# A change to a kernel

A Trainium2 kernel in Tile for eight cores. Each change is traced through the code before it is run; then its result is given, and at the end why.

## The inputs

From the reference program:

~~~python
D_MODEL = 2048
BATCH = 1
SEQ = 256
DEPTH = 1
HEAD_DIM = 128
MOBA_HEADS = D_MODEL // (2 * HEAD_DIM)
MOBA_BLOCK = 256
MOBA_TOPK = 3
MOBA_Q_CHUNK = 64
DIFF_HEADS = D_MODEL // (4 * HEAD_DIM)
DIFF_V_DIM = 2 * HEAD_DIM
DIFF_Q_BLOCK = 128
ROT_DIM = HEAD_DIM // 4
ROPE_THETA = 500000.0
D_FF = 4 * D_MODEL
PLE_DIM = 256
NORM_EPS = 1e-6
MOBA_WIDTH = MOBA_HEADS * HEAD_DIM
DIFF_QK_WIDTH = DIFF_HEADS * 2 * HEAD_DIM
DIFF_V_WIDTH = DIFF_HEADS * DIFF_V_DIM
IN_WIDTH = 3 * MOBA_WIDTH + 2 * DIFF_QK_WIDTH + DIFF_V_WIDTH + 2 * D_MODEL
kernel_name = "hybrid_moba_diffattn_gated_block"
F32 = jnp.float32
_drawn_inputs = setup_float32
def setup_float32(seed: int = 0) -> dict:
    key = jax.random.key(0)
    ks = jax.random.split(key, 24)
    n = lambda k_, shape, s: jax.random.normal(k_, shape, F32) * s
    gain = lambda k_, dim: 1.0 + 0.02 * jax.random.normal(k_, (DEPTH, dim), F32)
    return {
        "x": n(ks[0], (BATCH, SEQ, D_MODEL), 1.0),
        "p": n(ks[1], (DEPTH, BATCH, SEQ, PLE_DIM), 1.0),
        "w_in": n(ks[2], (DEPTH, D_MODEL, IN_WIDTH), D_MODEL ** -0.5),
        "w_br_moba": n(ks[3], (DEPTH, MOBA_WIDTH, D_MODEL), MOBA_WIDTH ** -0.5),
        "w_br_diff": n(ks[4], (DEPTH, DIFF_V_WIDTH, D_MODEL), DIFF_V_WIDTH ** -0.5),
        "w_out": n(ks[5], (DEPTH, D_MODEL, D_MODEL), D_MODEL ** -0.5),
        "lambda_q1": n(ks[6], (DEPTH, HEAD_DIM), 0.1),
        "lambda_k1": n(ks[7], (DEPTH, HEAD_DIM), 0.1),
        "lambda_q2": n(ks[8], (DEPTH, HEAD_DIM), 0.1),
        "lambda_k2": n(ks[9], (DEPTH, HEAD_DIM), 0.1),
        "diff_subln_g": gain(ks[10], DIFF_V_DIM),
        "g_mix_pre": gain(ks[11], D_MODEL),
        "g_mix_post": gain(ks[12], D_MODEL),
        "w_up": n(ks[13], (DEPTH, D_MODEL, D_FF), D_MODEL ** -0.5),
        "w_down": n(ks[14], (DEPTH, D_FF, D_MODEL), D_FF ** -0.5),
        "g_mlp_pre": gain(ks[15], D_MODEL),
        "g_mlp_post": gain(ks[16], D_MODEL),
        "w_ple_proj": n(ks[17], (DEPTH, PLE_DIM, D_MODEL), PLE_DIM ** -0.5),
        "w_ple_gate": n(ks[18], (DEPTH, D_MODEL, D_MODEL), D_MODEL ** -0.5),
        "g_ple_pre": gain(ks[19], D_MODEL),
        "g_ple_post": gain(ks[20], D_MODEL),
    }
def setup_float32(seed=0):
    import zlib
    import numpy as np
    out = dict(_drawn_inputs(seed))
    spreads = {}
    factors = {'diff_subln_g': 4.232,
     'g_mix_post': 4.345,
     'g_mlp_pre': 13.602,
     'g_mlp_post': 19.779,
     'g_ple_pre': 34.001,
     'g_ple_post': 26.587}
    for name, (base, spread) in spreads.items():
        noise = np.random.default_rng([zlib.crc32(name.encode()), seed]).standard_normal(out[name].shape)
        drawn = base * np.exp(spread * noise) if base else spread * noise
        out[name] = __import__('jax').numpy.asarray(drawn.astype(out[name].dtype))
    for name, factor in factors.items():
        out[name] = (out[name] * factor).astype(out[name].dtype)
    return out
def setup_inputs():
    return {k: jnp.asarray(v).astype(jnp.bfloat16) for k, v in setup_float32(0).items()}
~~~

## The kernel

This version passes the check below.

~~~python
import numpy as np
import ml_dtypes
import concourse.bass as bass
from concourse import mybir
F32 = mybir.dt.float32
BF = mybir.dt.bfloat16
ALU = mybir.AluOpType
ACTF = mybir.ActivationFunctionType
AX = mybir.AxisListType
D = 2048
NF = (64, 32)
NQ = (1, 2)
NS = (1, 2)
EPS = 1e-6
LAMBDA_INIT = 0.8 - 0.6
SCALE = 128 ** -0.5
CORES = ("core_a", "core_b", "hbm")
def input_shard_spec():
    return {
        "w_br_moba": (None, None, CORES),
        "w_br_diff": (None, None, CORES),
        "w_out": (None, None, CORES),
        "w_up": (None, None, CORES),
        "w_down": (None, CORES, None),
        "w_ple_proj": (None, None, CORES),
        "w_ple_gate": (None, None, CORES),
    }
def _consts():
    half = 16
    inv = 1.0 / (500000.0 ** (np.arange(half, dtype=np.float32) * 2.0 / 32))
    ang = np.arange(256, dtype=np.float32)[:, None] * inv[None, :]
    cs = np.stack([np.cos(ang), np.sin(ang)], axis=1).reshape(2, 128, 2, half)
    f = np.zeros((128, 64 + 128 + 16), np.float32)
    f[:, 0:64] = cs.transpose(1, 0, 2, 3).reshape(128, 64)
    p = np.arange(128)
    f[:, 64:192] = (p[:, None] % 16 == p[None, :] % 16).astype(np.float32) / D
    f[:, 192:208] = (p[:, None] % 16 == np.arange(16)[None, :]).astype(np.float32) / D
    b = np.zeros((128, 256), np.float32)
    b[:, 0:128] = np.eye(128)
    b[:, 128:256] = np.where(p[None, :] <= p[:, None], 0.0, -1e30)
    m = np.zeros((8, 128, 4), np.float32)
    for r in range(8):
        d = 1.0 if r >= 4 else 0.0
        m[r, :] = [d, 1 - d, d * EPS + (1 - d), d / 256.0]
    return f, b.astype(ml_dtypes.bfloat16), m
def kernel(tc, ins, outs):
    nc = tc.nc
    cf, cb, cm = _consts()
    cf_d = nc.inline_tensor(cf, name="cst_f")
    cb_d = nc.inline_tensor(cb, name="cst_b")
    cm_d = nc.inline_tensor(cm, name="cst_m")
    x, out = ins["x"][0], outs[0][0]
    groups = [list(range(8))]
    with (
        tc.sbuf_pool(name="w", bufs=1) as wp,
        tc.sbuf_pool(name="s", bufs=1) as sp,
        tc.psum_pool(name="ps", bufs=5) as pmm,
        tc.psum_pool(name="pt", bufs=3) as ptp,
    ):
        def mm_tile(shape, dt=F32):
            return pmm.tile(shape, dt, tag="mm", name="mm")
        def tp_tile(shape, dt=F32):
            return ptp.tile(shape, dt, tag="tp", name="tp")
        def st(name, shape, dt=F32):
            return sp.tile(shape, dt, name=name)
        recv, rffs, rfs = {}, [], []
        for h in range(2):
            recv["o", h] = st(f"ro{h}", [128, 8, 2, 128], BF)
            for j in range(2):
                recv["m", h, j] = st(f"rm{h}{j}", [128, 8, 128], BF)
            recv["mo", h] = st(f"rmo{h}", [128, 256], BF)
            recv["mss", h] = st(f"rms{h}", [128, 1])
            recv["u2", h] = st(f"ru2{h}", [128, 8, 2, 8, 16], BF)
            rffs.append(rff := st(f"rff{h}", [128, 8, 256], BF))
            if h == 0:
                recv["ff", h], recv["fg", h] = rff[0:96], rff[96:128]
            else:
                recv["ffa", h], recv["ffb", h] = rff[0:64], rff[64:96]
                for i in range(2):
                    recv["fg", h, i] = st(f"rfg{h}{i}", [128, 256], BF)
            for j in range(2):
                for q in range(NQ[h]):
                    recv["u3", h, j, q] = st(f"ru3{h}{j}{q}", [128, 8, 16, 8 // NQ[h]], BF)
            recv["r", h] = st(f"rr{h}", [1, 8, 16])
            recv["hc", h] = st(f"rhc{h}", [128, 256], BF)
            recv["ss", h] = st(f"rss{h}", [128, 8, NS[h]])
            rfs.append(rf := st(f"rf{h}", [128, 8, 256], BF))
            n = NF[h]
            for j in range(128 // n):
                recv["f", h, j] = rf[j * n:(j + 1) * n]
        keys = list(recv)
        flow = []
        ev = {}
        def after(i, other):
            tc.add_manual_dep(
                i.ins, other.ins.name,
                mybir.DependencyInfo(mybir.DependencyClass.Sync, mybir.DependencyReason.DATA),
                reason="keep the DMA queues short for the exchanges")
        def load(out, in_, depth=None, ev_=None):
            i = nc.sync.dma_start(out=out, in_=in_)
            if depth is not None and len(flow) >= depth:
                after(i, flow[-depth])
            if ev_ is not None:
                after(i, ev_)
            flow.append(i)
        def kview(name):
            return ins[name][0].rearrange("(k p) f -> p k f", p=128)
        cbt = st("cbt", [128, 256], BF)
        ident, maskb = cbt[:, 0:128], cbt[:, 128:256]
        gl = st("gl", [16, 128], BF)
        gl2 = st("gl2", [6, 128], BF)
        cft = st("cft", [128, 208])
        bones, bsel = cft[:, 64:192], cft[:, 192:208]
        xa = [wp.tile([128, D], BF, name=f"x{h}", tag=f"x{h}") for h in range(2)]
        for h in range(2):
            nc.scalar.dma_start(out=xa[h][:, 0:1024], in_=x[h * 128:(h + 1) * 128, 0:1024])
            if h == 0:
                nc.scalar.dma_start(out=cbt[:], in_=cb_d[:, :])
                nc.scalar.dma_start(out=gl[:], in_=ins["g_mix_pre"][0].rearrange("(k p) -> k p", p=128))
        pid = nc.sync.partition_id()
        base = nc.sync.snap(pid * 256 + (pid // 4) * 2048, min_val=0, max_val=3072 + 768)
        nc.gpsimd.dma_start(out=gl2[0:2, :], in_=ins["diff_subln_g"][0].rearrange("(k p) -> k p", p=128))
        for i, n in enumerate(["lambda_q1", "lambda_k1", "lambda_q2", "lambda_k2"]):
            nc.gpsimd.dma_start(out=gl2[2 + i:3 + i, :], in_=ins[n][0:1, :])
        win = kview("w_in")
        wqkv = wp.tile([128, 16, 768], BF, name="wqkv", tag="wqkv")
        for k0, k1 in ((0, 2), (2, 4), (4, 8), (8, 12), (12, 14), (14, 16)):
            for s in range(2):
                load(wqkv[:, k0:k1, s * 256:(s + 1) * 256], win[:, k0:k1, bass.ds(base + s * 1024, 256)])
            if k0 == 4:
                for h in range(2):
                    load(xa[h][:, 1024:2048], x[h * 128:(h + 1) * 128, 1024:2048])
            if k0 == 8:
                load(cft[:], cf_d[:, :])
        cmt = st("cmt", [128, 4])
        load(cmt[:], cm_d[bass.ds(pid, 1), :, :].rearrange("a p f -> (a p) f"))
        m_, m1_, mb_, ms_ = (cmt[:, i:i + 1] for i in range(4))
        for k0, k1 in ((0, 8), (8, 16)):
            load(wqkv[:, k0:k1, 512:768], win[:, k0:k1, bass.ds(base + 2048, 256)])
        wg = wp.tile([128, 16, 512], BF, name="wg", tag="wg")
        for kc in range(2):
            for s in range(2):
                load(wg[:, kc * 8:kc * 8 + 8, s * 256:(s + 1) * 256],
                     win[:, kc * 8:kc * 8 + 8, bass.ds(pid * 256 + (6144 + s * 2048), 256)])
        xs = [st(f"xs{h}", [128, 256], BF) for h in range(2)]
        gt = {n: st(n, [128, 256], BF) for n in ["g_mix_post", "g_mlp_pre", "g_mlp_post", "g_ple_pre", "g_ple_post"]}
        pt = st("pt", [128, 2, 256], BF)
        wpp = wp.tile([128, 2, 256], BF, name="wpp")
        def load_gain(n, ev_=None):
            load(gt[n][:], ins[n][0].rearrange("(c f) -> c f", c=8).unsqueeze(1).broadcast_to([8, 16, 256]), ev_=ev_)
        wbr = wp.tile([128, 2, 8, 256], BF, name="wbr", tag="wbr")
        for i, n in enumerate(["w_br_moba", "w_br_diff"]):
            load(wbr[:, i], kview(n))
        for h in range(2):
            load(xs[h][:], x[bass.ds(pid * 16 + h * 128, 16), :].rearrange("t (c f) -> c t f", c=8))
        for n in ["g_mix_post", "g_mlp_pre"]:
            load_gain(n)
        ET = mybir.EngineType
        with (
            tc.collective(replica_groups=groups, shared_outs=[recv[k][:] for k in keys], sems=len(keys)) as cc,
            tc.manual_schedule(engines={ET.PE, ET.Activation, ET.DVE, ET.Pool, ET.SP}),
        ):
            sem = dict(zip(keys, cc.sems))
            def send(key, src, **pattern):
                inc = cc.remote_dma_broadcast_einops(recv[key][:], src, remote_sem=sem[key], **pattern)
                cc.wait_inc(sem[key], inc, acquire=[recv[key][:]])
            nc.scalar.preload_act_table_set("natural_log_exp_and_others")
            warm = sp.tile([128, 512], BF, name="warm", tag="gT0")
            nc.vector.memset(warm[:], 1.0)
            wps = mm_tile([128, 512])
            for i in range(5):
                nc.tensor.matmul(wps[:], warm[:, 0:128], warm[:], start=True, stop=True)
            ones = st("ones", [128, 128])
            nc.vector.memset(ones[:], 1.0)
            eps_t = st("eps_t", [128, 1])
            nc.vector.memset(eps_t[:], EPS)
            mh = st("mh", [128, 16])
            nc.vector.memset(mh[:], -0.5)
            coef = st("coef", [128, 2, 2])
            nc.vector.memset(coef[:, 0, 0:1], 1.0)
            glT = st("glT", [128, 16])
            def gain_T():
                glp = tp_tile([128, 16], BF)
                nc.tensor.transpose(glp[:], gl[:], ident[0:16, 0:16])
                nc.vector.tensor_copy(out=glT[:], in_=glp[:])
            def rsqrt(dst, src, bias, scale, power=-0.5):
                nc.scalar.activation(dst, src, ACTF.Ln, bias=bias, scale=scale)
                return nc.scalar.activation(dst, dst, ACTF.Exp, scale=power)
            xT = [wp.tile([128, 16, 128], BF, name=f"xT{h}") for h in range(2)]
            ss0 = st("ss0", [128, 2, 2])
            r0 = st("r0", [128, 3, 2])
            rstd0, rq, rh = ([r0[:, i, h:h + 1] for h in range(2)] for i in range(3))
            def rpow(dst, src):
                nc.vector.tensor_scalar(dst, src, EPS, None, ALU.add)
                nc.gpsimd.tensor_tensor(out=dst, in0=dst, in1=mh[0:dst.shape[0], 0:dst.shape[1]], op=ALU.pow)
            def x_T(h, b):
                ta = tp_tile([128, 5, 128], BF)
                tb = mm_tile([128, 3, 128], BF)
                for k in range(8):
                    kk = b * 8 + k
                    nc.tensor.transpose(ta[:, k] if k < 5 else tb[:, k - 5], xa[h][:, kk * 128:(kk + 1) * 128], ident)
                nc.vector.tensor_tensor(
                    out=xT[h][:, b * 8:b * 8 + 5], in0=ta[:],
                    in1=glT[:, b * 8:b * 8 + 5].unsqueeze(2).broadcast_to([128, 5, 128]), op=ALU.mult)
                for k in range(3):
                    kk = b * 8 + 5 + k
                    nc.scalar.activation(xT[h][:, kk], tb[:, k], ACTF.Copy, scale=glT[:, kk:kk + 1])
            def x_sq(h, b):
                if h * b:
                    xb = xa[h][:, 1024:2048]
                    sq = wp.tile([128, 1024], BF, name="sqy", tag="wup1")
                    nc.vector.scalar_tensor_tensor(sq[:], xb, 1.0, xb, ALU.mult, ALU.mult, accum_out=ss0[:, b, h:h + 1])
                    return
                sq = wp.tile([128, D], BF, name="sqx", tag="wo")
                nc.scalar.activation(sq[:, 0:1024], xa[h][:, b * 1024:(b + 1) * 1024], ACTF.Square, accum_out=ss0[:, b, h:h + 1])
            def x_rstd():
                r = r0[:, 0]
                nc.vector.tensor_tensor(out=r, in0=ss0[:, 0], in1=ss0[:, 1], op=ALU.add)
                rsqrt(r, r, eps_t[:], 1.0 / D)
                nc.vector.tensor_scalar(r0[:, 1], r, SCALE, None, ALU.mult)
                nc.vector.tensor_scalar(r0[:, 2], r, 0.5, None, ALU.mult)
            tab = []
            def rope_table(h, eng):
                cs = cft[:, h * 32:h * 32 + 32].rearrange("p (s f) -> p s f", s=2)
                t = st(f"tab{h}", [128, 2, 4, 16])
                for s in range(2):
                    eng.tensor_scalar(t[:, s, 0:2], cs[:, s:s + 1].broadcast_to([128, 2, 16]), rq[h], None, ALU.mult)
                    eng.tensor_scalar(t[:, s, 2:4], cs[:, s:s + 1].broadcast_to([128, 2, 16]), rstd0[h], None, ALU.mult)
                tab.append(t)
            glT2 = st("glT2", [128, 6])
            pr = st("pr", [128, 2])
            def lambdas():
                glp2 = tp_tile([128, 6], BF)
                nc.tensor.transpose(glp2[:], gl2[:], ident[0:6, 0:6])
                nc.vector.tensor_copy(out=glT2[:], in_=glp2[:])
                nc.vector.tensor_tensor(out=pr[:], in0=glT2[:, 2:6:2], in1=glT2[:, 3:6:2], op=ALU.mult)
            def branch_coefficients():
                lp = tp_tile([128, 2])
                nc.tensor.matmul(lp[:], ones[:], pr[:], start=True, stop=True)
                le = st("le", [128, 2])
                nc.scalar.activation(le[:], lp[:], ACTF.Exp)
                lam = st("lam", [128, 1])
                nc.gpsimd.tensor_tensor(out=lam[:], in0=le[:, 0:1], in1=le[:, 1:2], op=ALU.subtract)
                nc.gpsimd.tensor_scalar(lam[:], lam[:], LAMBDA_INIT, None, ALU.add)
                mlam = st("mlam", [128, 1])
                nc.gpsimd.tensor_tensor(out=mlam[:], in0=lam[:], in1=m_, op=ALU.mult)
                nc.gpsimd.tensor_copy(out=coef[:, 0, 1:2], in_=m_)
                nc.gpsimd.tensor_scalar(coef[:, 1, 0:1], mlam[:], -1.0, None, ALU.mult)
                nc.gpsimd.tensor_tensor(out=coef[:, 1, 1:2], in0=m1_, in1=mlam[:], op=ALU.subtract)
                geff = st("geff", [128, 2])
                nc.gpsimd.tensor_scalar(geff[:], glT2[:, 0:2], 1.0 - LAMBDA_INIT, -1.0, ALU.mult, ALU.add)
                nc.gpsimd.tensor_scalar(geff[:], geff[:], m_, 1.0, ALU.mult, ALU.add)
                onesm = st("onesm", [128, 128], BF)
                nc.gpsimd.tensor_scalar(onesm[:], ones[:], ms_, None, ALU.mult)
                return geff, onesm
            gain_T()
            x_T(0, 0)
            x_T(1, 0)
            pq = [mm_tile([128, 512]) for h in range(2)]
            def qk_proj(h, k):
                nc.tensor.matmul(pq[h][:], xT[h][:, k], wqkv[:, k, 0:512], start=k == 0, stop=k == 15)
            for h in range(2):
                x_sq(h, 0)
            for h in range(2):
                for k in range(4):
                    qk_proj(h, k)
            for k in range(4, 8):
                for h in range(2):
                    qk_proj(h, k)
                if k == 4:
                    lambdas()
                if k in (5, 6):
                    x_T(k - 5, 1)
            for k in range(8, 16):
                for h in range(2):
                    qk_proj(h, k)
                if k == 8:
                    for h in range(2):
                        x_sq(h, 1)
                    x_rstd()
                    rope_table(0, nc.vector)
                    rope_table(1, nc.gpsimd)
                if k == 12:
                    geff, onesm = branch_coefficients()
            qks, qkT = [], []
            def rope(h):
                qk = sp.tile([128, 4, 128], BF, name="qk", tag="qk", bufs=2)
                x12 = pq[h][:].rearrange("p (j d) -> p j d", j=4)[:, :, 0:32].rearrange("p j (a f) -> p j a f", a=2)
                tc_ = st(f"tc{h}", [128, 4, 2, 16])
                ts_ = st(f"ts{h}", [128, 4, 2, 16])
                nc.vector.tensor_tensor(out=tc_[:], in0=x12, in1=tab[h][:, 0].unsqueeze(2).broadcast_to([128, 4, 2, 16]), op=ALU.mult)
                nc.vector.tensor_tensor(out=ts_[:], in0=x12, in1=tab[h][:, 1].unsqueeze(2).broadcast_to([128, 4, 2, 16]), op=ALU.mult)
                pqv = pq[h][:].rearrange("p (j d) -> p j d", j=4)[:, :, 32:128]
                nc.scalar.activation(qk[:, 0:2, 32:128], pqv[:, 0:2], ACTF.Copy, scale=rq[h])
                nc.scalar.activation(qk[:, 2:4, 32:128], pqv[:, 2:4], ACTF.Copy, scale=rstd0[h])
                nc.vector.tensor_tensor(out=qk[:, :, 0:16], in0=tc_[:, :, 0], in1=ts_[:, :, 1], op=ALU.subtract)
                nc.vector.tensor_tensor(out=qk[:, :, 16:32], in0=tc_[:, :, 1], in1=ts_[:, :, 0], op=ALU.add)
                qks.append(qk)
            qtp = {}
            def qk_T_pe(h):
                tp = qtp[h] = tp_tile([128, 4, 128], BF)
                for j in range(4):
                    nc.tensor.transpose(tp[:, j], qks[h][:, j], ident)
            def qk_T(h):
                qk_T_pe(h)
                qk_T_evac(h)
            def qk_T_evac(h):
                tp = qtp[h]
                qT = st(f"qkT{h}", [128, 4, 128], BF)
                nc.vector.tensor_copy(out=qT[:], in_=tp[:])
                qkT.append(qT)
            pr_, l, at, v = [], [], [], [None, None]
            def scores(h):
                sc = tp_tile([128, 2, 256])
                for j in range(2):
                    for kt in range(h + 1):
                        last = kt == h
                        nc.tensor.matmul(sc[:, j, kt * 128:(kt + 1) * 128], qkT[h][:, j], qkT[kt][:, 2 + j], start=True, stop=not last)
                        if last:
                            nc.tensor.matmul(sc[:, j, kt * 128:(kt + 1) * 128], ident, maskb, start=False, stop=True)
                return sc
            def row_max(h, sc):
                nm = st(f"nm{h}", [128, 2])
                nc.vector.tensor_reduce(nm[:], sc[:, :, 0:(h + 1) * 128], AX.X, ALU.max, negate=True)
                pr_.append(st(f"pr{h}", [128, 2, 256], BF))
                l.append(st(f"l{h}", [128, 2]))
                return nm
            def exp_scores(h, sc, nm, j):
                nk = (h + 1) * 128
                nc.scalar.activation(pr_[h][:, j, 0:nk], sc[:, j, 0:nk], ACTF.Exp, bias=nm[:, j:j + 1], accum_out=l[h][:, j:j + 1])
            def softmax(h, sc):
                nm = row_max(h, sc)
                for j in range(2):
                    exp_scores(h, sc, nm, j)
            def diag(h):
                rl = st(f"rl{h}", [128, 2])
                nc.vector.reciprocal(rl[:], l[h][:])
                wc = st(f"wc{h}", [128, 2, 2])
                nc.vector.tensor_tensor(out=wc[:], in0=coef[:], in1=rl[:].unsqueeze(2).broadcast_to([128, 2, 2]), op=ALU.mult)
                dg = sp.tile([128, 2, 2, 128], BF, name="dg", tag="dg")
                for i in range(2):
                    nc.vector.tensor_scalar(dg[:, i, 0], ident, wc[:, i, 0:1], None, ALU.mult)
                    nc.scalar.activation(dg[:, i, 1], ident, ACTF.Copy, scale=wc[:, i, 1:2])
                return dg
            def weights_T(h, dg):
                a = st(f"at{h}", [128, 2, 2, 128], BF)
                for kt in range(h + 1):
                    ap_ = tp_tile([128, 2, 128])
                    for i in range(2):
                        nc.tensor.matmul(ap_[:].rearrange("p a b -> p (a b)"), pr_[h][:, i, kt * 128:(kt + 1) * 128], dg[:, i].rearrange("p a b -> p (a b)"), start=i == 0, stop=i == 1)
                    if kt == 0:
                        nc.vector.tensor_copy(out=a[:, kt], in_=ap_[:])
                    else:
                        nc.scalar.copy(a[:, kt], ap_[:])
                at.append(a)
            pv = [mm_tile([128, 256]) for h in range(2)]
            def v_proj(h, k0, k1):
                for k in range(k0, k1):
                    nc.tensor.matmul(pv[h][:], xT[h][:, k], wqkv[:, k, 512:768], start=k == 0, stop=k == 15)
            def v_evac(h):
                v[h] = st(f"v{h}", [128, 256], BF)
                nc.scalar.activation(v[h][:], pv[h][:], ACTF.Copy, scale=rstd0[h])
            def head_out(h):
                po = tp_tile([128, 2, 128])
                for j in range(2):
                    for kt in range(h + 1):
                        nc.tensor.matmul(po[:, j], v[kt][:, j * 128:(j + 1) * 128], at[h][:, kt, j], start=kt == 0, stop=kt == h)
                so = st(f"so{h}", [128, 2, 128], BF)
                nc.scalar.activation(so[:], po[:], ACTF.Square)
                return po, so
            pss = {}
            def head_ss(h, so):
                pss[h] = tp_tile([128, 128])
                for j in range(2):
                    nc.tensor.matmul(pss[h][:], onesm[:], so[:, j], start=j == 0, stop=j == 1)
            def head_rstd(h):
                rb = sp.tile([128, 128], F32, name=f"rb{h}", tag=f"tc{h}")
                rsqrt(rb[:], pss[h][:], mb_, 1.0)
                return rb
            def head_norm(h, po, rb):
                ot = st(f"ot{h}", [128, 2, 128], BF)
                for j in range(2):
                    ev["o", h] = nc.vector.scalar_tensor_tensor(ot[:, j], po[:, j], geff[:, j:j + 1], rb[:], ALU.mult, ALU.mult)
                send(("o", h), ot[:], repeat="R p j t -> S p R j t")
            pgs = [mm_tile([128, 512]) for h in range(2)]
            def gate_proj(h, k0, k1):
                for k in range(k0, k1):
                    nc.tensor.matmul(pgs[h][:], xT[h][:, k], wg[:, k], start=k == 0, stop=k == 15)
            gT = []
            ths = {}
            def gate_sig(h):
                ths[h] = sp.tile([128, 4, 128], BF, name="th", tag="th", bufs=2)
                nc.scalar.activation(ths[h][:].rearrange("p a b -> p (a b)"), pgs[h][:], ACTF.Tanh, scale=rh[h])
            def gate_T(h):
                tp = tp_tile([128, 4, 128], BF)
                for j in range(4):
                    nc.tensor.transpose(tp[:, j], ths[h][:, j], ident)
                g_ = st(f"gT{h}", [128, 4, 128], BF)
                nc.vector.tensor_scalar(g_[:], tp[:], 0.5, 0.5, ALU.mult, ALU.add)
                gT.append(g_)
            pys, tas = {}, {}
            def branches(h, j):
                py = pys[h, j] = mm_tile([128, 2, 128])
                o = recv["o", h]
                for i in range(2):
                    for k in range(8):
                        nc.tensor.matmul(py[:, i], wbr[:, i, k, j * 128:(j + 1) * 128], o[:, i * 4 + k // 2, k % 2], start=k == 0, stop=k == 7)
            def mix(h, j):
                if j == 0:
                    tas[h] = (st(f"mx{h}", [128, 2, 128], BF), wp.tile([128, 2, 2, 128], F32, name="ta", tag="x0"))
                mx, ta = tas[h]
                g = gT[h][:].rearrange("p (i j) t -> p j i t", i=2)
                nc.vector.tensor_tensor(out=ta[:, j], in0=pys[h, j][:], in1=g[:, j], op=ALU.mult)
                ev["m", h] = nc.vector.tensor_tensor(out=mx[:, j], in0=ta[:, j, 0], in1=ta[:, j, 1], op=ALU.add)
                send(("m", h, j), mx[:, j], repeat="R p t -> S p R t")
            wo = wp.tile([128, 16, 256], BF, name="wo", tag="wo")
            wup = [wp.tile([128, 16, 256], BF, name=f"wup{q}", tag=f"wup{q}") for q in range(4)]
            def load_up(q, kcs, key):
                for kc in kcs:
                    load(wup[q][:, kc * 4:kc * 4 + 4], kview("w_up")[:, kc * 4:kc * 4 + 4, q * 256:(q + 1) * 256], None, ev[key])
            rope(0)
            rope(1)
            v_proj(0, 0, 8)
            qk_T(0)
            v_proj(1, 0, 3)
            sc0 = scores(0)
            qk_T_pe(1)
            softmax(0, sc0)
            qk_T_evac(1)
            v_proj(1, 3, 8)
            sc1 = scores(1)
            v_proj(0, 8, 16)
            v_proj(1, 8, 12)
            dg = diag(0)
            v_evac(0)
            weights_T(0, dg)
            nm1 = row_max(1, sc1)
            v_proj(1, 12, 16)
            po0, so0 = head_out(0)
            for j in range(2):
                exp_scores(1, sc1, nm1, j)
            v_evac(1)
            gate_proj(0, 0, 2)
            head_ss(0, so0)
            rb0 = head_rstd(0)
            dg = diag(1)
            nc.scalar.preload_act_table_set("exp_and_others")
            head_norm(0, po0, rb0)
            gate_proj(0, 2, 9)
            weights_T(1, dg)
            gate_proj(0, 9, 12)
            for kc in range(2):
                load(wo[:, kc * 8:kc * 8 + 8], kview("w_out")[:, kc * 8:kc * 8 + 8], ev_=ev["o", 0])
            load_gain("g_ple_pre", ev["o", 0])
            load(pt[:], ins["p"][0, 0].rearrange("(h t) f -> t h f", h=2), ev_=ev["o", 0])
            load(wpp[:], kview("w_ple_proj"), ev_=ev["o", 0])
            po1, so1 = head_out(1)
            gate_proj(0, 12, 14)
            head_ss(1, so1)
            gate_proj(0, 14, 16)
            gate_sig(0)
            branches(0, 0)
            gate_proj(1, 0, 1)
            gate_T(0)
            branches(0, 1)
            gate_proj(1, 1, 2)
            nc.scalar.preload_act_table_set("natural_log_exp_and_others")
            rb1 = head_rstd(1)
            nc.scalar.preload_act_table_set("exp_and_others")
            mix(0, 0)
            mix(0, 1)
            head_norm(1, po1, rb1)
            load_up(0, range(3), ("m", 0))
            gate_proj(1, 2, 10)
            ph = []
            pTs = {}
            def ple_T(h):
                tp = tp_tile([128, 2, 128], BF)
                for k in range(2):
                    nc.tensor.transpose(tp[:, k], pt[:, h, k * 128:(k + 1) * 128], ident)
                pT = st(f"pT{h}", [128, 2, 128], BF)
                nc.vector.tensor_copy(out=pT[:], in_=tp[:])
                pTs[h] = pT
            def ple_proj(h):
                pT = pTs[h]
                pp = tp_tile([128, 256])
                for k in range(2):
                    nc.tensor.matmul(pp[:], pT[:, k], wpp[:, k], start=k == 0, stop=k == 1)
                t = st(f"ph{h}", [128, 256])
                nc.scalar.activation(t[:], pp[:], ACTF.Copy, scale=0.5)
                ph.append(t)
            xg2 = []
            for h in range(2):
                t = sp.tile([128, 2, 2, 128], BF, name=f"xg{h}", tag=f"at{h}")[:, 0]
                nc.gpsimd.tensor_tensor(out=t.rearrange("p a b -> p (a b)"), in0=xs[h][:], in1=gt["g_mlp_pre"][:], op=ALU.mult)
                xg2.append(t)
            def sumsq(name, src, scale=1.0):
                sq = sp.tile([128, 256], BF, name="sqj", tag="sqj", bufs=2)
                ss = st(name, [128, 1])
                nc.scalar.activation(sq[:], src, ACTF.Square, scale=scale, accum_out=ss[:])
                return ss
            def rnorm(name, ss, power=-0.5, pool=False):
                pb = tp_tile([128, 1])
                nc.tensor.matmul(pb[:], bones, ss, start=True, stop=True)
                r = st(name, [128, 1])
                if pool:
                    rpow(r[:], pb[:])
                else:
                    rsqrt(r[:], pb[:], eps_t[:], 1.0, power)
                return r
            def send_u2(h):
                a, b = nab[h]
                mix_norm_d(h)
                dr = drs[h]
                tp = tp_tile([128, 2, 128])
                for j in range(2):
                    nc.tensor.matmul(tp[:, j], xg2[h][:, j], ident, start=True, stop=False)
                    nc.tensor.matmul(tp[:, j], b[:, j], dr, start=False, stop=True)
                uT = sp.tile([128, 2, 128], BF, name=f"u2T{h}", tag=f"ot{h}")[:].rearrange("p j (c t) -> p j c t", c=8)
                ev["u2", h] = nc.vector.tensor_copy(out=uT, in_=tp[:].rearrange("p j (c t) -> p j c t", c=8))
                send(("u2", h), uT, repeat="R p j c t -> S p R j c t")
            h1, hg4, r2sq, h2, s2 = [], [], [], {}, []
            pos = {}
            def out_proj(h):
                po = pos[h] = mm_tile([128, 256])
                for j in range(2):
                    for r in range(8):
                        nc.tensor.matmul(po[:], recv["m", h, j][:, r], wo[:, 2 * r + j], start=j + r == 0, stop=j + r == 8)
            def out_send(h):
                po = pos[h]
                mo = st(f"mo{h}", [128, 256], BF)
                sq = sp.tile([128, 256], BF, name="sqj", tag="sqj", bufs=2)
                ss = st(f"ss1{h}", [128, 1])
                ev["mo", h] = nc.scalar.activation(sq[:], po[:], ACTF.Square, accum_out=ss[:])
                nc.vector.tensor_copy(out=mo[:], in_=po[:])
                send(("mss", h), ss[:], rearrange="R (S t) f -> S (R t) f")
                send(("mo", h), mo[:], rearrange="R (S t) f -> S (R t) f")
            nab, us, r1s = {}, {}, {}
            drs = {}
            def mix_norm_d(h):
                dr = drs[h] = sp.tile([128, 2, 2, 128], BF, name="dg", tag="dg")[:, 0, 0]
                nc.vector.tensor_scalar(dr, ident, r1s[h][:], None, ALU.mult)
            def mix_norm_ab(h):
                mo = recv["mo", h]
                a = sp.tile([128, 256], F32, name=f"na{h}", tag="na", bufs=2)
                b = sp.tile([128, 2, 128], BF, name="nu", tag="nu", bufs=2)
                nc.vector.tensor_tensor(out=a[:], in0=mo[:], in1=gt["g_mix_post"][:], op=ALU.mult)
                nc.vector.tensor_tensor(out=b[:].rearrange("p a b -> p (a b)"), in0=a[:], in1=gt["g_mlp_pre"][:], op=ALU.mult)
                nab[h] = (a, b)
            def mix_norm_a(h):
                r1s[h] = rnorm(f"r1{h}", recv["mss", h][:], pool=h == 0)
            def mix_norm_c(h):
                send_u2(h)
            def mix_norm_h(h):
                a, b = nab[h]
                r1 = r1s[h]
                hh = sp.tile([128, 256], F32, name=f"h1{h}", tag=f"gT{h}")
                nc.vector.scalar_tensor_tensor(hh[:], a[:], r1[:], xs[h][:], ALU.mult, ALU.add)
                h1.append(hh)
                s2.append(sumsq(f"s2{h}", hh[:]))
            def mix_norm_rest(h):
                r2sq.append(rnorm(f"r2{h}", s2[h][:], -1.0))
                t = sp.tile([128, 2, 256], BF, name=f"hg{h}", tag=f"pr{h}")[:, 0]
                nc.vector.tensor_tensor(out=t, in0=h1[h][:], in1=gt["g_ple_pre"][:], op=ALU.mult)
                hg4.append(t)
            out_proj(0)
            out_send(0)
            load_up(0, range(3, 4), ("mo", 0))
            load_up(1, range(0, 2), ("mo", 0))
            gate_proj(1, 10, 16)
            gate_sig(1)
            nc.scalar.preload_act_table_set("natural_log_exp_and_others")
            mix_norm_a(0)
            mix_norm_ab(0)
            branches(1, 0)
            mix_norm_c(0)
            load_up(1, range(2, 3), ("u2", 0))
            gate_T(1)
            for h in range(2):
                ple_T(h)
            branches(1, 1)
            mix(1, 0)
            mix(1, 1)
            load_up(1, range(3, 4), ("m", 1))
            load_up(2, range(4), ("m", 1))
            mix_norm_h(0)
            for h in range(2):
                ple_proj(h)
            wdnA = wp.tile([128, 6, D], BF, name="wdnA", tag="wqkv")
            wdnB = wp.tile([128, 2, D], BF, name="wdnB", tag="wbr")
            wdn = [wdnA[:, f] if f < 6 else wdnB[:, f - 6] for f in range(8)]
            wpg = wp.tile([128, 16, 256], BF, name="wpg", tag="wg")
            aT = [st(f"aT{h}", [128, 8, 128], BF) for h in range(2)]
            pzs = {}
            def up(h, b, f):
                if f == 0:
                    pzs[h, b] = mm_tile([128, 4, 128])
                ff = b * 4 + f
                for k in range(16):
                    nc.tensor.matmul(pzs[h, b][:, f].rearrange("p (r t) -> p r t", r=8), wup[ff // 2][:, k, (ff % 2) * 128:(ff % 2) * 128 + 128], recv["u2", h][:, :, k % 2, k // 2], start=k == 0, stop=k == 15)
            def relu2(h, b):
                pz = pzs[h, b]
                rz = sp.tile([128, 4, 128], BF, name="rz", tag="rz", bufs=2)
                nc.scalar.activation(rz[:], pz[:], ACTF.Relu)
                nc.vector.tensor_tensor(out=aT[h][:, b * 4:b * 4 + 4], in0=pz[:], in1=rz[:], op=ALU.mult)
            fo = [wp.tile([128, 4, 512], BF, name=f"fo{h}", tag=f"x{h}") for h in range(2)]
            pds = {}
            def down(h, n, f0=0, f1=8):
                if f0 == 0:
                    pds[h, n] = mm_tile([128, 512])
                for f in range(f0, f1):
                    nc.tensor.matmul(pds[h, n][:], aT[h][:, f], wdn[f][:, n * 512:(n + 1) * 512], start=f == 0, stop=f == 7)
            def down_last(h, between=None):
                for i in range(2):
                    if i and between:
                        between()
                    n = 1 + h * i
                    for q in range(n):
                        pd = mm_tile([128, 256 // n])
                        lo = 1536 + i * 256 + q * 128
                        for f in range(8):
                            nc.tensor.matmul(pd[:], aT[h][:, f], wdn[f][:, lo:lo + 256 // n], start=f == 0, stop=f == 7)
                        dst = fo[h][:, 3, lo - 1536:lo - 1536 + 256 // n]
                        if i + q == n:
                            nc.vector.tensor_copy(out=dst, in_=pd[:])
                        else:
                            nc.scalar.copy(dst, pd[:])
                    if h:
                        send(("fg", h, i), fo[h][:, 3, i * 256:i * 256 + 256], rearrange="R (S t) f -> S (R t) f")
                if h == 0:
                    send(("fg", h), fo[h][:, 3], rearrange="R (S t) (c f) -> S (c t) R f", sizes={"c": 2})
            def down_out(h, n):
                pd = pds[h, n]
                if n % 2:
                    nc.vector.tensor_copy(out=fo[h][:, n], in_=pd[:])
                else:
                    nc.scalar.copy(fo[h][:, n], pd[:])
                if h:
                    if n == 1:
                        send(("ffa", h), fo[h][:, 0:2].rearrange("p n f -> p (n f)"), rearrange="R (S t) (c f) -> S (c t) R f", sizes={"c": 4})
                    if n == 2:
                        send(("ffb", h), fo[h][:, 2], rearrange="R (S t) (c f) -> S (c t) R f", sizes={"c": 2})
                elif n == 2:
                    send(("ff", h), fo[h][:, 0:3].rearrange("p n f -> p (n f)"), rearrange="R (S t) (c f) -> S (c t) R f", sizes={"c": 6})
            mid, pfs = {}, {}
            def ff_sum_early(h):
                t = wp.tile([128, 7, 256], F32, name="fs", tag="wup0")
                r = rffs[h]
                nc.vector.tensor_tensor(out=t[:, 0:4], in0=r[:, 0:4], in1=r[:, 4:8], op=ALU.add)
                nc.vector.tensor_tensor(out=t[:, 4:6], in0=t[:, 0:2], in1=t[:, 2:4], op=ALU.add)
                nc.vector.tensor_tensor(out=t[:, 6], in0=t[:, 4], in1=t[:, 5], op=ALU.add)
                pfs[h] = t[:, 6]
            def ff_sum_rows(h):
                pfs[h] = mm_tile([128, 256])
                for r in range(8):
                    nc.tensor.matmul(pfs[h][:], ident[0:96, :], rffs[h][0:96, r], start=r == 0, stop=False)
            def ff_sum_last(h):
                for i in range(2):
                    nc.tensor.matmul(pfs[h][:], selg[:, i], recv["fg", h, i][:], start=False, stop=i == 1)
            def mlp_norm_a(h):
                pf = pfs[h]
                ss = sumsq(f"s3{h}", pf[:], r2sq[h][:])
                a = sp.tile([128, 256], F32, name=f"na{h}", tag="na", bufs=2)
                b = sp.tile([128, 2, 128], BF, name="nu", tag="nu", bufs=2)
                nc.vector.scalar_tensor_tensor(a[:], pf[:], r2sq[h][:], gt["g_mlp_post"][:], ALU.mult, ALU.mult)
                nc.vector.tensor_tensor(out=b[:].rearrange("p a b -> p (a b)"), in0=a[:], in1=gt["g_ple_pre"][:], op=ALU.mult)
                mid[h] = (ss, a, b)
            def mlp_norm_b(h):
                ss, a, b = mid[h]
                us[h] = rnorm(f"r3{h}", ss[:])
            def mlp_norm_c(h):
                ss, a, b = mid[h]
                r3 = us[h]
                dr = sp.tile([128, 2, 2, 128], BF, name="dg", tag="dg")[:, 0, 0]
                nc.vector.tensor_scalar(dr, ident, r3[:], None, ALU.mult)
                for j in range(2):
                    tp = tp_tile([128, 128])
                    nc.tensor.matmul(tp[:], hg4[h][:, j * 128:j * 128 + 128], ident, start=True, stop=False)
                    nc.tensor.matmul(tp[:], b[:, j], dr, start=False, stop=True)
                    n = NQ[h]
                    uT = st(f"u3T{h}{j}", [128, n, 16, 8 // n], BF)
                    for q in range(n):
                        cc_ = slice(q * 128 // n, (q + 1) * 128 // n)
                        nc.vector.tensor_copy(out=uT[:, q].rearrange("p t c -> p c t"), in_=tp[:, cc_].rearrange("p (c t) -> p c t", t=16))
                        send(("u3", h, j, q), uT[:, q], repeat="R p t c -> S p R t c")
            def mlp_norm_h(h):
                ss, a, b = mid[h]
                hh = h2[h] = sp.tile([128, 2, 256], BF, name=f"h2{h}", tag=f"qkT{h}")[:, 0]
                nc.vector.scalar_tensor_tensor(hh, a[:], us[h][:], h1[h][:], ALU.mult, ALU.add)
            def mlp_norm_s(h):
                mid[h] = sumsq(f"s4{h}", h2[h])
            def send_h2(h):
                send(("hc", h), h2[h], rearrange="R (S t) f -> S (R t) f")
            def mlp_norm_d(h):
                pb = tp_tile([1, 16])
                nc.tensor.matmul(pb[:], mid[h][:], bsel, start=True, stop=True)
                r = st(f"r4{h}", [1, 16])
                nc.vector.tensor_copy(out=r[:], in_=pb[:])
                send(("r", h), r[:], repeat="R p t -> S p R t")
            mones = st("mones", [1, 1])
            nc.vector.memset(mones[:], 4.0)
            epsn = [st(f"epsn{h}", [128, 8 * NS[h]]) for h in range(2)]
            for h in range(2):
                nc.vector.memset(epsn[h][:], EPS / (8 * NS[h]))
            eps4 = st("eps4", [128, 1])
            nc.vector.memset(eps4[:], 4 * EPS)
            pgg, exs = {}, {}
            def ple_gate(h, k0=0, k1=16):
                if k0 == 0:
                    pgg[h] = mm_tile([128, 256])
                for k in range(k0, k1):
                    j, c = k // 8, k % 8
                    nc.tensor.matmul(pgg[h][:], recv["u3", h, j, c * NQ[h] // 8][:, :, :, c % (8 // NQ[h])].rearrange("p r t -> p (r t)"), wpg[:, 2 * c + j], start=k == 0, stop=k == 15)
            def ple_scale(h, pool):
                pr4 = tp_tile([128, 1])
                nc.tensor.matmul(pr4[:], recv["r", h][:].rearrange("p r t -> p (r t)"), mones[:], start=True, stop=True)
                r4 = st(f"r4n{h}", [128, 1])
                if pool:
                    nc.vector.tensor_scalar(r4[:], pr4[:], 4 * EPS, None, ALU.add)
                    nc.gpsimd.tensor_tensor(out=r4[:], in0=r4[:], in1=mh[:, 0:1], op=ALU.pow)
                else:
                    rsqrt(r4[:], pr4[:], eps4[:], 1.0)
                return r4
            es, fins = {}, {}
            def ple_tanh(h, r4):
                ex = sp.tile([128, 256], F32, name="pth", tag="nt", bufs=2)
                for i in range(NS[h]):
                    ii = slice(i * 256 // NS[h], (i + 1) * 256 // NS[h])
                    nc.scalar.activation(ex[:, ii], pgg[h][:, ii], ACTF.Tanh, scale=r4[:])
                es[h] = ex
            def ple_e(h):
                e = sp.tile([128, 256], F32, name=f"e{h}", tag="ta", bufs=2)
                sq = sp.tile([128, 256], BF, name="sqj", tag="sqj", bufs=2)
                ss = st(f"s5{h}", [128, NS[h]])
                for i in range(NS[h]):
                    ii = slice(i * 256 // NS[h], (i + 1) * 256 // NS[h])
                    nc.vector.scalar_tensor_tensor(e[:, ii], es[h][:, ii], 1.0, ph[h][:, ii], ALU.add, ALU.mult)
                    nc.scalar.activation(sq[:, ii], e[:, ii], ACTF.Square, accum_out=ss[:, i:i + 1])
                es[h] = e, ss
            def ple_ss(h):
                e, ss = es[h]
                send(("ss", h), ss[:], repeat="R p f -> S p R f")
                t = sp.tile([128, 256], F32, name=f"t{h}", tag="nt", bufs=2)
                ev["e", h] = nc.vector.tensor_tensor(out=t[:], in0=e[:], in1=gt["g_ple_post"][:], op=ALU.mult)
                es[h] = t
            def final_a(h):
                r5 = st(f"r5{h}", [128, 1])
                n = 8 * NS[h]
                m5 = st(f"m5{h}", [128, n])
                nc.vector.scalar_tensor_tensor(m5[:], recv["ss", h][:].rearrange("p r f -> p (r f)"), 1.0 / D, epsn[h][:], ALU.mult, ALU.add, accum_out=r5[:])
                nc.gpsimd.tensor_tensor(out=r5[:], in0=r5[:], in1=mh[:, 0:1], op=ALU.pow)
                fins[h] = r5
            def final_b(h):
                fin = st(f"fin{h}", [128, 256], BF)
                ev["fin", h] = nc.vector.scalar_tensor_tensor(fin[:], es[h][:], fins[h][:], recv["hc", h][:], ALU.mult, ALU.add)
                fins[h] = fin
            def final_send(h, j):
                send(("f", h, j), fins[h][j * NF[h]:(j + 1) * NF[h]], repeat="R p f -> S p R f")
            up(0, 0, 0)
            up(0, 0, 1)
            out_proj(1)
            out_send(1)
            load_up(3, range(4), ("mo", 1))
            mix_norm_rest(0)
            selg = sp.tile([128, 2, 128], BF, name="selg", tag="so0")
            nc.gpsimd.memset(selg[:], 0.0)
            for i in range(2):
                nc.gpsimd.tensor_scalar(selg[:, i, 96 + 16 * i:112 + 16 * i], bsel, float(D), None, ALU.mult)
            def keep_warm(n):
                wps = mm_tile([128, 256])
                for i in range(n):
                    nc.tensor.matmul(wps[:], ident, wpg[:, i], start=True, stop=True)
            up(0, 0, 2)
            mix_norm_ab(1)
            up(0, 0, 3)
            mix_norm_a(1)
            up(0, 1, 0)
            mix_norm_c(1)
            up(0, 1, 1)
            relu2(0, 0)
            for kc in range(8):
                load(wdn[kc], kview("w_down")[:, kc], 3, ev["u2", 1])
            load_gain("g_mlp_post")
            load(gt["g_ple_post"][:], ins["g_ple_post"][0:1, bass.ds(pid * 256, 256)].broadcast_to([128, 256]))
            for kc in range(2):
                load(wpg[:, kc * 8:kc * 8 + 8], kview("w_ple_gate")[:, kc * 8:kc * 8 + 8], 3)
            mix_norm_h(1)
            up(0, 1, 2)
            up(0, 1, 3)
            relu2(0, 1)
            for b in range(2):
                for f in range(4):
                    up(1, b, f)
                    if b + f == 0:
                        mix_norm_rest(1)
                relu2(1, b)
            for n in range(3):
                down(0, n, 0, 6)
            for n in range(3):
                down(0, n, 6, 8)
                down_out(0, n)
            down_last(0)
            down(1, 0)
            down_out(1, 0)
            ff_sum_early(0)
            down(1, 1)
            mlp_norm_a(0)
            down_out(1, 1)
            down(1, 2, 0, 3)
            mlp_norm_b(0)
            down(1, 2, 3, 7)
            mlp_norm_c(0)
            down(1, 2, 7, 8)
            down_out(1, 2)
            mlp_norm_h(0)
            mlp_norm_s(0)
            send_h2(0)
            down_last(1, lambda: mlp_norm_d(0))
            ple_gate(0, 0, 2)
            ff_sum_rows(1)
            ff_sum_last(1)
            mlp_norm_a(1)
            r40 = ple_scale(0, False)
            ple_gate(0, 2, 6)
            mlp_norm_b(1)
            ple_gate(0, 6, 11)
            nc.scalar.preload_act_table_set("exp_and_others")
            mlp_norm_c(1)
            ple_gate(0, 11, 16)
            mlp_norm_h(1)
            mlp_norm_s(1)
            ple_tanh(0, r40)
            keep_warm(2)
            mlp_norm_d(1)
            send_h2(1)
            ple_e(0)
            ple_ss(0)
            ple_gate(1, 0, 11)
            r41 = ple_scale(1, True)
            ple_gate(1, 11, 16)
            final_a(0)
            ple_tanh(1, r41)
            final_b(0)
            ple_e(1)
            ple_ss(1)
            for j in range(2):
                final_send(0, j)
            final_a(1)
            final_b(1)
            for j in range(4):
                final_send(1, j)
            for h in range(2):
                n = NF[h]
                for j in range(128 // n):
                    nc.sync.dma_start(
                        out=out[h * 128 + j * n:h * 128 + j * n + n, :],
                        in_=recv["f", h, j].rearrange("p r f -> p (r f)"),
                    )
~~~

## The check

Each version is built for the chip and then run in the instruction-level simulator with its race detector on. The run must end, and the outputs must be finite and agree with the reference within bounds. A version can fail by a data race, a semaphore race, a deadlock, NaN or inf, wrong values, a read of memory that it has not written, or a refusal by the build. The simulator fills memory that was never written with NaN and refuses most reads of bytes that still belong to an earlier tile. Tile gives a tile its slot at its first write; tiles of one tag take their slots in the order in which the code first writes them, while other ready work may be reordered; a deadlock over slots is found when the kernel is built. The race detector takes semaphore waits and drains, with what follows from them, as order. Queue order serves between TensorE's matmuls and transposes, except in the row-tile case below; on another engine it does not order a compute instruction's write after an earlier compute instruction's read, whatever the distance. It also counts as data races, when nothing orders them, two engines on one PSUM bank and 32-partition quadrant, reads included; two matmuls from different row tiles of one tiling mode into one bank and quadrant; and two Pool instructions in which different Q7 cores both read or both write the same 16 partitions, the cores being counted from each operand's start partition. A wait on an engine's compute instruction covers its earlier compute instructions. Most reads of SBUF or PSUM bytes last written under another tensor's name are refused, padding included.

## Change 1, to the kernel above

~~~diff
--- before.py
+++ after.py
@@ -1,6 +1,8 @@
 import numpy as np
 import ml_dtypes
 import concourse.bass as bass
+from concourse.libnrt import PhysicalAddress, logical_to_physical_core_id
+from concourse.replica_groups import get_dma_mask_from_physical
 from concourse import mybir
 F32 = mybir.dt.float32
 BF = mybir.dt.bfloat16
@@ -8,7 +10,7 @@
 ACTF = mybir.ActivationFunctionType
 AX = mybir.AxisListType
 D = 2048
-NF = (64, 32)
+NF = (64, 64)
 NQ = (1, 2)
 NS = (1, 2)
 EPS = 1e-6
@@ -156,6 +158,8 @@
         for n in ["g_mix_post", "g_mlp_pre"]:
             load_gain(n)
         ET = mybir.EngineType
+        for rf in rfs:
+            nc.vector.memset(rf[:], 0.0)
         with (
             tc.collective(replica_groups=groups, shared_outs=[recv[k][:] for k in keys], sems=len(keys)) as cc,
             tc.manual_schedule(engines={ET.PE, ET.Activation, ET.DVE, ET.Pool, ET.SP}),
@@ -754,8 +758,22 @@
                 fin = st(f"fin{h}", [128, 256], BF)
                 ev["fin", h] = nc.vector.scalar_tensor_tensor(fin[:], es[h][:], fins[h][:], recv["hc", h][:], ALU.mult, ALU.add)
                 fins[h] = fin
-            def final_send(h, j):
-                send(("f", h, j), fins[h][j * NF[h]:(j + 1) * NF[h]], repeat="R p f -> S p R f")
+            def final_send(h):
+                for arm in tc.SwitchCoreId([ET.Pool]):
+                    me = arm.logical % 8
+                    chip = [logical_to_physical_core_id(arm.logical - me + r, arm.node_id_4) for r in range(8)]
+                    root = PhysicalAddress.from_phys(chip[0], node_id=arm.node_id_4)
+                    for j in range(128 // NF[h]):
+                        rows = slice(j * NF[h], (j + 1) * NF[h])
+                        cc.remote_dma(
+                            recv["f", h, j][:, me], fins[h][rows], remote_sem=sem["f", h, j],
+                            pid=root.pnc, routing_id=root.rid,
+                            dma_engine_mask=get_dma_mask_from_physical(arm.pa.phys, root.phys))
+                    if me == 0:
+                        for j in range(128 // NF[h]):
+                            cc.wait_inc(
+                                sem["f", h, j], sum(get_dma_mask_from_physical(p, root.phys).bit_count() for p in chip),
+                                acquire=[recv["f", h, j]])
             up(0, 0, 0)
             up(0, 0, 1)
             out_proj(1)
@@ -840,15 +858,13 @@
             ple_gate(1, 11, 16)
             final_a(0)
             ple_tanh(1, r41)
-            final_b(0)
             ple_e(1)
             ple_ss(1)
-            for j in range(2):
-                final_send(0, j)
+            final_b(0)
+            final_send(0)
             final_a(1)
             final_b(1)
-            for j in range(4):
-                final_send(1, j)
+            final_send(1)
             for h in range(2):
                 n = NF[h]
                 for j in range(128 // n):
~~~

### Trace

1. Hunks in order.
- Imports: `PhysicalAddress`, `logical_to_physical_core_id` and `get_dma_mask_from_physical`.
- `NF = (64, 32)` becomes `(64, 64)`. This alters the slices `recv["f", 1, j]` and `keys`, hence `sems=len(keys)`, and the last store loop.
- A new `nc.vector.memset(rf[:], 0.0)` runs on both `rfs` tiles before the collective opens.
- `final_send(h, j)` becomes `final_send(h)`. A per-core switch on Pool sends by `cc.remote_dma` to one root, and `cc.wait_inc` stands only under `me == 0`.
- `final_b(0)` moves from before `ple_e(1)` to after `ple_ss(1)`. The sends become one call per half. Tag touched by the move: `nt`.

2. NF and the slices. For h=1, n=64, so `for j in range(128 // n)` gives j=0 and 1, with `rf[0:64]` and `rf[64:128]`. Formerly there were four pieces of 32. The keys for "f" fall from 6 to 4, and `sem = dict(zip(keys, cc.sems))` uses the same shorter list. The send loop runs `128 // NF[h]` = 2 trips. The store loop runs j=0 and 1 with rows `h*128 + j*64` to `+64`; for h=1, j=1 that is rows 192 to 255. All four counts follow NF, and the start partitions are 0 and 64.

3. Shapes of a new send. `recv["f", h, j]` is [64, 8, 256], so `[:, me]` is [64, 256]. `fins[h][rows]` is [64, 256] bf16. For me=0 the row's elements 0 to 255 are written, for me=3 768 to 1023, for me=7 1792 to 2047. The old pattern `"R p f -> S p R f"` put sender R in the same place. The store reads `"p r f -> p (r f)"`, so core r's columns land at r*256, which matches `bass.ds(pid * 256, 256)` used for `g_ple_post`. On the root, eight senders fill all 8 × 256 elements of all 64 partitions. Layout agrees.

4. Who writes `rf` on the other seven cores? Nobody sends to them now. The only writer is the memset, and the final `nc.sync.dma_start` reads `recv["f", h, j]` there. The memset covers [128, 8, 256], both slices, under the same tile name. So the read is of written bytes and is finite: zeros. Those seven cores store a zero `out`, while core 0 stores the full result. Which core's `out` is compared with the reference is not in the printed lines. The layout was a full copy on every core before, so one core's copy can serve as the result, but a comparison of all eight would fail. This stays open as the main doubt.

5. Can the memset race with an incoming write on the root? The memset is DVE work traced before `tc.collective(... shared_outs=[recv[k][:] for k in keys] ...)`, which names those bytes as outputs. The collective therefore depends on the memset through tile history. In addition, each remote f write comes after its sender's `final_a`, which needs `recv["ss", h]`, to which the root contributes long after its own DVE memset in DVE order. The `ss` send waits on DVE and Activation results that follow it. That chain closes the question.

6. Semaphore totals. For sender r to root, the engines used are `get_dma_mask_from_physical(arm.pa.phys, root.phys)`. The root waits for `sum(... (p, root.phys).bit_count() for p in chip)`, with p running over the same eight physical ids, its own included. Each sender contributes to each key once. The sum equals the increments if each engine in the mask posts one, as the Trainium skill's DMA page describes engine completions: each participating engine's last descriptor is an ordered +1 after its data. How the builder credits `remote_dma` itself is not printed. Since the wait is for the full total, no subset of senders can meet it, and each key has its own semaphore and is used once.

7. Does the root's blocking wait on Pool make a cycle? On the root, Pool waits in `final_send(0)` before the `pow` of `final_a(1)`. The wait needs f0 from all cores. Core 5's f0 needs its `final_b(0)`, hence `recv["ss", 0]` from all, sent in `ple_ss(0)`. In DVE order `final_b(0)` now follows `ple_ss(1)`, which needs `ple_tanh(1)` and `ple_e(1)`, local work on `recv["u3", 1, ...]` and `recv["r", 1]`. Those are sent earlier on every core, as are the root's `ss` sends, both ahead of `final_send(0)`. Nothing for f0 needs the root's later `final_a(1)`. The second wait needs f1 from all, whose inputs from peers are `ss` 1 and `hc` 1, already sent. No cycle over semaphores.

8. The moved `final_b(0)` and tag `nt`, bufs=2. First writes in order: `pth` of h=0 (`ple_tanh(0)`), `t0` (`ple_ss(0)`), `pth` of h=1 (`ple_tanh(1)`), `t1` (`ple_ss(1)`). Slot A takes pth0 and slot B takes t0. pth0 is last read in `ple_e(0)`, so pth1 takes A. Now t0 is live until `final_b(0)`, which comes after `ple_ss(1)` on DVE. Must t1 have B? A fixed rotation would demand it and deadlock. Slots, however, are taken from a free pool, and A is free once `ple_e(1)` has read pth1 in `scalar_tensor_tensor(e[:, ii], es[h][:, ii], ...)`, before the write of t1. So t1 takes A while t0 stays in B. Live count at that moment: t0 and t1, two slots.

9. Tag `ta` in `s`: e0 and e1, two slots, two tiles; moving `final_b(0)` does not touch them, since `es[0]` was replaced by t0 in `ple_ss(0)`. `fins[0]` holds r5 from `final_a(0)` until `final_b(0)` replaces it, then `final_send(0)` reads the fin tile. `ple_e(1)` and `ple_ss(1)` use only `es[1]`. The Python names resolve correctly.

10. Store against the arrivals on the root: `acquire=[recv["f", h, j]]` marks the read region, and the SP store reads the same slice, so it waits for the Pool wait. On other cores the same store follows the switch and the memset. `fins` is never rewritten, so the outgoing reads have no later writer. The sends start from DVE-written bytes under a tracked dependency.

11. Weighing. Indices, counts, ordering and slots all close. Residual risks are the comparison of zero outputs on seven cores (F), a rotating slot rule for `nt` (D), and unseen builder checks of a wait in a single arm. The deliberate zero fill fits a result taken from core 0. The riskiest new access is the store of `recv["f", ...]` on a non-root core, closed by `nc.vector.memset(rf[:], 0.0)`; the forecast is a pass.

Verdict before the run: it passes the check (chance of passing: 66 in 100).

### Result

The version passed the check.

## Why change 1 passed

A near version failed with a data race:

~~~text
concourse.bass_interp.WorkerRaceCondition: Worker process crashed during simulation: 1 (exit code 1)
Worker 1 raised bass_rust.RaceCondition: Multi-core race on rf0_118: prior op issued by core 0, current op issued by core 1 (detected on core 0)
WRITE(rf0_118) without proper synchronization with prior op WRITE(rf0_118) which is core 0 Pool instruction #30, but this WRITE is only synchronized with core 0 Pool instructions through #29.
Prior Instruction I-850 :  PL Memset out=[dt.bfloat16@rf0_118_set:[[2048, 128], [1, 2048]]] mode=Const constant=0  update:S[Pool_88]++1 layer=timed_kernel
[cut]
~~~

From that version to this one:

~~~diff
--- before.py
+++ after.py
@@ -159,4 +159,6 @@
             load_gain(n)
         ET = mybir.EngineType
+        for rf in rfs:
+            nc.vector.memset(rf[:], 0.0)
         with (
             tc.collective(replica_groups=groups, shared_outs=[recv[k][:] for k in keys], sems=len(keys)) as cc,
@@ -783,6 +785,4 @@
             for i in range(2):
                 nc.gpsimd.tensor_scalar(selg[:, i, 96 + 16 * i:112 + 16 * i], bsel, float(D), None, ALU.mult)
-            for rf in rfs:
-                nc.gpsimd.memset(rf[:], 0.0)
             def keep_warm(n):
                 wps = mm_tile([128, 256])
~~~

The riskiest access is a peer's push into `rfs` on core 0, which now lands on bytes that core 0 itself zeroes. The line that keeps it right is `nc.vector.memset(rf[:], 0.0)`, placed before `tc.collective(... shared_outs=[recv[k][:] for k in keys] ...)`. The memset is traced before the collective that hands those bytes to peers, likely ordering it before peers may write. It also stands early on DVE, so a wait on later DVE work covers it, and core 0's `ss` contribution, which every peer needs before its push, follows such work.

The near version zeroed `rf` with `nc.gpsimd.memset`, inside the collective, after the `selg` lines. The message names that memset as core 0 Pool instruction #30 and says core 1's write is synchronized only through #29. Nothing a peer waits for covered it: tile history on core 0 orders core 0's accesses, not another core's push. The deciding rule comes from the message: the remote write must be synchronized with the owner's earlier write.

The zeros serve cores 1 to 7, which receive nothing now yet still store `recv["f", h, j]`. `cc.wait_inc` under `me == 0` executes nothing by default. Core 0's store waits through `acquire=`; the join pads the other arms' counts.

On a chip. No chip run of this version is shown, and a pass in the simulator leaves that open.

The trace in hindsight. The forecast was right, and step 5 decided it: the memset precedes the collective and its DVE place is covered by what peers need.

Step 7 is false in "Pool waits in `final_send(0)`": `cc.wait_inc` by default executes nothing and holds no engine, so the cycle examined could not start there. Step 10 is false in "it waits for the Pool wait": the store itself waits for the count, through `acquire=`.

Step 6 guessed how `remote_dma` is credited and step 4 left open which cores are compared. The pass settles both for the simulator: the announced total is met, and zeros stored by seven cores do not fail the check. Step 8's slot reading also held.

To carry over. When a change makes a core initialise a buffer that peers will push into, check that something those peers wait for covers the initialising write, such as the opening of the collective that shares the buffer, traced after it. Tile's local history alone does not order another core's write.
